# A change to a kernel

A Trainium2 kernel in raw Bass. Each change is traced through the code before it is run; then its result is given, and at the end why.

## The inputs

From the reference program:

~~~python
D_MODEL = 1024
BATCH = 1
SEQ = 256
DEPTH = 2
PLE_DIM = 256
ROPE_THETA = 500000.0
NORM_EPS = 1e-6
Q_BLOCK = 128
DA_HEADS = 4
DA_DQK = 64
DA_DV = 2 * DA_DQK
DA_ROT = DA_DQK // 4
SSD_HEADS = 8
SSD_HEADDIM = 64
SSD_DINNER = SSD_HEADS * SSD_HEADDIM
SSD_GROUPS = 2
SSD_DSTATE = 128
SSD_CONV = 4
SSD_CHUNK = 128
SSD_CONV_DIM = SSD_DINNER + 2 * SSD_GROUPS * SSD_DSTATE
GLA_HEADS = 4
GLA_DK = 64
GLA_DV = 128
GLA_GATE_RANK = 16
GLA_GATE_NORMALIZER = 16.0
GLA_CHUNK = 64
DA_WIDTH = DA_HEADS * DA_DV
GLA_WIDTH = GLA_HEADS * GLA_DV
MIX_WIDTH = DA_WIDTH + SSD_DINNER + GLA_WIDTH
D_FF = -(-8 * D_MODEL // (3 * 256)) * 256
IN_SIZES = (
    DA_HEADS * 2 * DA_DQK,
    DA_HEADS * 2 * DA_DQK,
    DA_WIDTH,
    SSD_DINNER,
    SSD_CONV_DIM,
    SSD_HEADS,
    GLA_HEADS * GLA_DK,
    GLA_HEADS * GLA_DK,
    GLA_WIDTH,
    GLA_WIDTH,
    GLA_GATE_RANK,
)
IN_COLS = sum(IN_SIZES)
IN_SPLITS = tuple(int(v) for v in np.cumsum(IN_SIZES)[:-1])
DEPTH_2 = 4
def setup_inputs(seed=0):
    out = dict(first_inputs(seed))
    for name, value in second_inputs(seed + 1).items():
        if name != "x":
            out[name + "_2"] = value
    return out
def setup_inputs(seed=0):
    import zlib
    import numpy as np
    out = dict(_drawn_inputs(seed))
    spreads = {}
    factors = {'da_q_norm': 5.793,
     'da_k_norm': 5.641,
     'da_lambda_q1': 4.074,
     'da_lambda_k2': 3.647,
     'da_sub_norm': 5.756,
     'ssd_conv_b': 2.928,
     'ssd_norm': 4.26,
     'gla_b_gate': 8.0,
     'gla_norm': 7.303,
     'ffn_norm': 3.312,
     'norm_gain_2': 7.431,
     'moba_qk_gain_2': 8.0,
     'swa_qk_gain_2': 8.0,
     'swa_sinks_2': 200.0}
    for name, (base, spread) in spreads.items():
        noise = np.random.default_rng([zlib.crc32(name.encode()), seed]).standard_normal(out[name].shape)
        drawn = base * np.exp(spread * noise) if base else spread * noise
        out[name] = __import__('jax').numpy.asarray(drawn.astype(out[name].dtype))
    for name, factor in factors.items():
        out[name] = (out[name] * factor).astype(out[name].dtype)
    return out
~~~

## The kernel

This version passes the check below. Parts that the changes do not touch are left out, as marked.

~~~python
import math
from contextlib import ExitStack
import numpy as np
import concourse.bass as bass
from concourse import mybir
F32 = mybir.dt.float32
F32R = mybir.dt.float32r
BF16 = mybir.dt.bfloat16
I32 = mybir.dt.int32
ALU = mybir.AluOpType
ACT = mybir.ActivationFunctionType
AX = mybir.AxisListType.X
P = 128
D = 1024
KT = D // P
S = 256
# ... lines 17 to 19 left out
DEPTH = 2
# ... lines 21 to 28 left out
TWO_PI_PARTS = (6.28125, 0.0019340515136718750, 1.2556659146e-06)
def constants():
    p = np.arange(P)
    q = np.arange(P)
    ident = np.eye(P)
# ... lines 34 to 53 left out
    ang = (np.arange(S, dtype=np.float32)[None, :] * inv2[p % 32][:, None]).astype(np.float32)
    cos2, sin2 = np.cos(ang.astype(np.float64)), np.sin(ang.astype(np.float64))
    inv1 = (np.float32(500000.0) ** (-np.arange(0, 16, 2, dtype=np.float32) / np.float32(16))).astype(np.float32)
    inv = np.where(p % 64 < 16, inv1[p % 8], 0.0)[:, None]
# ... lines 58 to 60 left out
    at, cols = {}, 0
    for name, a in parts.items():
        at[name] = (cols, cols + a.shape[1])
        cols += a.shape[1]
    return np.concatenate([a.astype(np.float32) for a in parts.values()], 1), at
ATT_STEP = dict(v_copied=1, pv_done=1, y_ready=1, scores=2, qk_ready=1, y_high=1)
NORMED = dict(qk_sq=1, qk_ss=1, qk_rs=1, qk_n=1, qk_rot=1, negmax=2, exps=2)
KINDS = {
    "da": dict(ATT_STEP, **NORMED, p_ready=1, p_tr=1, pt_ready=1, y_sq=1, y_ss=1, y_rs=1, y_whole=1),
    "moba": dict(ATT_STEP, **NORMED, p_ready=2, p_tr=2, pt_ready=2),
# ... lines 71 to 77 stand in the diff
ADA_SLOTS = 4
ADA_BLOCK = ADA_SLOTS * P
ADA_BLOCKS = 6 * D // ADA_BLOCK
SLOT_MIX, SLOT_PLE, SLOT_ADA, SLOT_FF, SLOT_SMALL = 0, 2, 4, 8, 11
N_SLOTS = 15
# ... lines 83 to 89 left out
def schedule():
    phases, at = [], {}
    def phase(kind, counts, **more):
        phases.append((kind, dict(at), more))
        for k, v in counts.items():
            at[k] = at.get(k, 0) + v
# ... lines 96 to 115 left out
        counts.update(high2=0, unit_done2=0)
        phase("att", counts, att=kind, n=n, **more)
    def add(**more):
        phase("add", dict(x_ready=4), **more)
    def ffn(ada=None, **more):
        counts = dict(silu_ready=NF, mid=NF, mid_high=NF, mid_ready=NF, up_done=NF, down_done=NF,
                      w_high=3 * NF - 2, **slots(SLOT_FF, [NF - 1, NF - 1, NF]))
        if ada is not None:
            counts.update(ada_sums=ADA_BLOCKS, ada_stored=ADA_BLOCKS, **slots(SLOT_ADA, [ADA_BLOCKS] * ADA_SLOTS))
        start = dict(at)
        phase("ffn", counts, ada=ada, **more)
        return start
# ... lines 128 to 133 stand in the diff
        for g in range(2):
            phase("gla", dict(GLA, **slots(SLOT_MIX, [1] * 8), **slots(SLOT_SMALL + 1, [1])), layer=l, g=g)
        add(gate=None, last=("slot7", 1))
        norm(gain=("ffn", l), split="ffn", layer=l, stack=1)
        ada_at = ffn(ada=l, layer=l, stack=1)
        add(gate=None, last=("down_done", 0))
        phase("ada_units", {}, ada=l, start=ada_at)
        phase("ple", dict(ple_t=1, ple_tc=1, ple_s=KT, ple_d=KT, x_ready=4,
# ... lines 142 to 145 left out
        kind = ("sb", "moba", "swa")[l % 3]
# ... lines 147 to 149 left out
        attention(kind, 8, layer=l)
        if ada_at:
            phase("ada_end", {}, ada=l + 1, start=ada_at)
        add(gate=(l, 2), last=("unit_done3", 0))
# ... lines 154 to 158 left out
        add(gate=(l, 5), last=("down_done", 0))
    phase("store", dict())
    return phases
def two_stacks(nc, a, table_dram, cols, out):
    phases = schedule()
    ctx = ExitStack()
    with ctx:
        ctx.enter_context(nc.allow_non_contiguous_dma(reason="small parameters"))
        def sb(name, shape, dt=F32):
            return ctx.enter_context(nc.sbuf_tensor(name, shape, dt))
        const = sb("const", [P, table_dram.shape[1]])
# ... lines 170 to 176 left out
        pcol = sb("pcol", [P, 4, P])
        ada_bias = pcol[:, 2:4, :]
        lam_in = sb("lam_in", [P, DEPTH, 4, 64])
        lam_tmp = sb("lam_tmp", [P, DEPTH, 2, 64])
        lam = sb("lam", [P, DEPTH, 4])
        neg_lam = sb("neg_lam", [P, DEPTH])
        da_gain = sb("da_gain", [P, DEPTH])
        dt_bias = sb("dt_bias", [P, DEPTH, 8])
        a_neg = sb("a_neg", [P, DEPTH, 8])
        wg2 = sb("wg2", [16, DEPTH, 256])
        sinks = sb("sinks", [P, 16])
        a_log = sb("a_log", [P, DEPTH, 8])
        skip_all = sb("skip_all", [P, DEPTH, 8])
        skip = sb("skip", [P, DEPTH, 4])
        c_act = sb("c_act", [P, KT])
        mod = sb("mod", [P, DEPTH_2, ADA_TILES])
        mod_gain = sb("mod_gain", [P, DEPTH_2, 2, KT])
        pos_i = sb("pos_i", [P, S], I32)
        cos1 = sb("cos1", [P, S])
        sin1 = sb("sin1", [P, S])
        rs = sb("rs", [P, S])
# ... lines 198 to 200 left out
        ang, turns = qk[:, 0:256], qk[:, 256:512]
        ang2 = qkc[:, 0:256]
        ce, xdt = qk, qkc.rearrange("p (t h d) -> p t h d", t=TT, h=4)
        prow = sq2[:, :].rearrange("p (n c) -> p n c", n=4)
# ... lines 205 to 217 left out
        ysq = sb("ysq", [P, 512])
        ada_part, ada_rows = qkc, ysq
        conv, xbc = (x_rows[:, n, :].rearrange("p (j s) -> p j s", j=4) for n in range(2))
        z_sb = sb("z_sb", [P, 2, S])
# ... lines 222 to 242 left out
        acc = ctx.enter_context(nc.psum_tensor("acc", [P, KT, S], F32))
        bank = ctx.enter_context(nc.psum_tensor("bank", [P, 4, 512], F32))
        names = sorted({k for _, at, _ in phases for k in at if not k.startswith(("slot", "extra", "high", "unit_done"))})
        sem = {k: ctx.enter_context(nc.semaphore(k)) for k in names}
        slot_full = [ctx.enter_context(nc.semaphore(f"slot_full{n}")) for n in range(N_SLOTS)]
        slot_used = [ctx.enter_context(nc.semaphore(f"slot_used{n}")) for n in range(N_SLOTS)]
        slot_high = [ctx.enter_context(nc.semaphore(f"slot_high{n}")) for n in range(SLOT_FF)]
        unit_done = [ctx.enter_context(nc.semaphore(f"unit_done{n}")) for n in range(SLOT_FF)]
        loaded = ctx.enter_context(nc.semaphore("loaded"))
# ... lines 252 to 254 left out
        params_turned = ctx.enter_context(nc.semaphore("params_turned"))
        params_ready = ctx.enter_context(nc.semaphore("params_ready"))
        x_turned = ctx.enter_context(nc.semaphore("x_turned"))
        rows_ready = ctx.enter_context(nc.semaphore("rows_ready"))
        small_ready = ctx.enter_context(nc.semaphore("small_ready"))
        small_exp = ctx.enter_context(nc.semaphore("small_exp"))
        cact_ready = ctx.enter_context(nc.semaphore("cact_ready"))
        rope_ready = ctx.enter_context(nc.semaphore("rope_ready"))
        reduced = ctx.enter_context(nc.semaphore("reduced"))
        stored = ctx.enter_context(nc.semaphore("stored"))
        def C(name, lo=0, hi=None):
            b, e = cols[name]
            return const[:, b + lo:(e if hi is None else b + hi)]
        def B(n, lo=0, hi=512):
            return bank[:, n, lo:hi]
# ... lines 270 to 279 left out
        CONV_B, C_ROW, SSD_G = 96, 112, 120
        CONV_W, B_GATE, GLA_G, DA_SUB, DA_Q, DA_K, MOBA_G, SWA_G = 0, 64, 68, 70, 72, 74, 76, 78
# ... lines 282 to 285 left out
        def rows(n, lo, hi):
# ... lines 287 to 292 left out
        loads = [
# ... lines 294 to 322 left out
        def _(sp):
# ... lines 324 to 334 left out
            for kind, at, ph in phases:
# ... lines 336 to 339 left out
                if kind == "att":
# ... lines 341 to 364 left out
                    else:
# ... lines 366 to 374 left out
                        last = ph["n"] - 1
# ... lines 376 to 398 left out
                elif kind == "ffn":
# ... lines 400 to 416 left out
                    with sp.Fori(0, NF // 2 - 1) as i:
                        cols = [sp.snap((2 * i + b) * P + P) for b in range(2)]
                        rows = [sp.snap((2 * i + b) * P) for b in range(2)]
# ... lines 420 to 446 left out
        def _(pe):
            for n in range(N_SLOTS):
                pe.sem_inc(slot_used[n], 1)
            def wk(n, k):
                return wslot[:, n, P * k:P * k + P]
            def feature_tile(n, dst, uses, at=None):
                pe.wait_ge(slot_full[n], uses)
                for k in range(KT):
                    if at is not None:
                        pe.wait_ge(sem["h_ready"], at + k + 1)
                    mm = pe.matmul(dst, wk(n, k), hT[:, k, :], start=(k == 0), stop=(k == KT - 1))
                mm.then_inc(slot_used[n], 1)
                return mm
            def token_tiles(n, dst, uses):
# ... lines 461 to 464 left out
                mm.then_inc(slot_used[n], 1)
# ... lines 466 to 469 left out
            def ada_sum(at, block):
                s = SLOT_ADA + ADA_SLOTS - 1
                pe.wait_ge(slot_used[s], at.get(f"slot{s}", 0) + block + 2)
# ... lines 473 to 478 left out
            def split_tile(n, part, dst, ready, first=None):
                pe.wait_ge(slot_used[n], ready)
# ... lines 481 to 493 left out
            def add_out(n, y, tiles=range(KT), free=True):
                for m in tiles:
                    mm = pe.matmul(acc[:, m, :], wk(n, m), y, start=False, stop=False, skip_group_check=True)
                if free:
                    mm.then_inc(slot_used[n], 1)
            pe.wait_ge(consts_ready, 1)
            pe.wait_ge(x_loaded, 32)
            ident = C("ident")
            for m in range(KT):
                for t in range(TT):
                    mm = pe.transpose(acc[:, m, P * t:P * t + P], x_rows[:, t, P * m:P * m + P], ident)
# ... lines 505 to 511 stand in the diff
                n = ph["n"]
                g = lambda k: at.get(k, 0)
                normed = att != "sb"
# ... lines 515 to 557 left out
                def proj_v(i, t):
                    if t == 0:
                        loads = 32 if att == "swa" else 16
                        pe.wait_ge(slot_full[2], 16 * (g("slot2") + g("extra2")) + loads * (i + 1))
                        if isinstance(i, int):
                            pe.wait_ge(sem["h_ready"], g("h_ready"))
# ... lines 564 to 571 left out
                def out_sums(i):
                    pe.wait_ge(sem["y_sq"], g("y_sq") + i + 1)
                    pe.matmul(B(2, 0, 256), C("ones"), ysq[:, 0:256], start=True, stop=True).then_inc(sem["y_ss"], 1)
                def out(i):
                    pe.wait_ge(slot_used[3], g("slot3") + i + 2)
                    pe.wait_ge(sem["y_ready"], g("y_ready") + i + 1)
                    split_out(PART_DOWN).then_inc(unit_done[3], 1)
                def whole(i, first, prior):
# ... lines 580 to 611 left out
                last = n - 1
# ... lines 613 to 618 left out
            for kind, at, ph in phases:
                g = lambda k: at.get(k, 0)
                full = lambda n: 16 * (g(f"slot{n}") + g(f"extra{n}") + 1)
                if kind == "norm":
                    for k in range(KT):
                        if k % 2 == 0:
                            pe.wait_ge(sem["squares"], g("squares") + k // 2 + 1)
                        mm = pe.matmul(B(0, 0, 256), C("ones"), sqT[:, k, :], start=(k == 0), stop=(k == KT - 1))
                    mm.then_inc(sem["sumsq"], 1)
                    clear_acc()
# ... lines 629 to 636 stand in the diff
                    for t in range(TT):
                        for k in range(KT):
# ... lines 639 to 646 stand in the diff
                    for t in range(TT):
                        for h in range(4):
                            i = 4 * t + h
                            mm = pe.matmul(B(t, P * h, P * h + P), da[:, i:i + 1].broadcast_to([P, P]), C("upto"),
                                           start=True, stop=True)
                    mm.then_inc(sem["ssd_cum"], 1)
                    pe.wait_ge(sem["ssd_act"], g("ssd_act") + 1)
                    for t in range(TT):
                        for j in range(2):
                            mm = pe.transpose(B(2, 256 * t + P * j, 256 * t + P * j + P), xbc[:, j, P * t:P * t + P], ident)
                    mm.then_inc(sem["ssd_xtok"], 1)
                    pe.wait_ge(sem["ssd_cumc"], g("ssd_cumc") + 1)
                    pe.transpose(B(3, 128, 256), xbc[:, 2, 0:P], ident)
                    for t in range(TT):
# ... lines 661 to 666 stand in the diff
                    pe.wait_ge(sem["ssd_m"], g("ssd_m") + 1)
                    pe.wait_ge(sem["ssd_stc"], g("ssd_stc") + 1)
                    for h in range(4):
                        j, r = h // 2, slice(64 * (h % 2), 64 * (h % 2) + 64)
                        for t in range(TT):
                            mm = pe.matmul(bank[r, 2, 256 * j + P * t:256 * j + P * t + P], xdt[:, t, h, :],
                                           mt[:, t, P * h:P * h + P], start=True, stop=(t == 0))
# ... lines 674 to 683 stand in the diff
                        add_out(6 + j, y_sb[:, 256 * j:256 * j + 256])
                elif kind == "gla":
                    gg = ph["g"]
                    pe.wait_ge(slot_full[SLOT_SMALL + 1], full(SLOT_SMALL + 1))
                    for k in range(KT):
# ... lines 689 to 696 stand in the diff
                    for n in range(2):
                        token_tiles(2 + n, lambda t: B(1, 256 * t + P * n, 256 * t + P * n + P), full(2 + n))
                    for n in range(2):
                        feature_tile(4 + n, B(2, 256 * n, 256 * n + 256), full(4 + n))
                    pe.wait_ge(sem["gla_kee"], g("gla_kee") + 1)
                    pe.wait_ge(sem["gla_ev"], g("gla_ev") + 1)
                    for t in range(TT):
                        mm = pe.transpose(B(2, P * t, P * t + P), qkc[:, P * t:P * t + P], ident)
# ... lines 705 to 714 left out
                    for c in range(3):
                        t, r = c // 2, slice(64 * (c % 2), 64 * (c % 2) + 64)
                        for hh in range(2):
                            d = slice(64 * hh, 64 * hh + 64)
                            dst = bank[d, 3, 0:P] if c == 1 else bank[d, 2, 256 + 64 * c:384 + 64 * c]
# ... lines 720 to 735 left out
                    pe.matmul(B(2), C("ones"), ysq[:, :], start=True, stop=True).then_inc(sem["gla_ss"], 1)
                    pe.wait_ge(sem["gla_yn"], g("gla_yn") + 1)
                    for j in range(2):
                        pe.wait_ge(slot_full[6 + j], full(6 + j))
                        add_out(6 + j, y_sb[:, 256 * j:256 * j + 256])
                elif kind == "ffn":
                    ada = ph["ada"]
                    def up(f, b, first=False):
                        for n in range(2):
                            s = SLOT_FF + n
                            pe.wait_ge(slot_used[s], g(f"slot{s}") + f + 1)
# ... lines 747 to 782 left out
                elif kind == "ple":
# ... lines 784 to 791 left out
                    def ple_tile(i, b, reused):
# ... lines 793 to 799 left out
                        mm.then_inc(slot_used[s], 1)
# ... lines 801 to 805 left out
                        mm.then_inc(slot_used[s], 1)
# ... lines 807 to 819 left out
        def _(act):
            act.dma_start(x_rows[:, :, :], a["x"][0].rearrange("(t p) d -> p t d", p=P)).then_inc(x_loaded, 16)
            act.dma_start(const[:, :], table_dram).then_inc(x_loaded, 16)
            for dst, src in loads:
                act.dma_start(dst, src).then_inc(loaded, 16)
            def copy(dst, src):
                return act.activation(dst, src, ACT.Copy)
            def inverse_root(dst, src, n):
                act.activation(dst, src, ACT.Ln, scale=1.0 / n, bias=epst[:, 0:1])
                act.drain()
                return act.activation(dst, dst, ACT.Exp, scale=-0.5)
            def log_one_plus_exp(tmp, src, scale=1.0):
                act.activation(tmp, src, ACT.Abs, scale=scale)
                act.drain()
                act.activation(tmp, tmp, ACT.Exp, scale=-1.0)
                act.drain()
                return act.activation(tmp, tmp, ACT.Ln, bias=1.0)
# ... lines 837 to 851 stand in the diff
                act.wait_ge(slot_full[n], loads)
                copy(w_hi[:, part, :], wslot[:, n, :]).then_inc(slot_high[n], 1)
            def unit_loads(at, att, n, i):
                return 16 * (at.get(f"slot{n}", 0) + at.get(f"extra{n}", 0)) + (32 if att == "swa" and n == 1 else 16) * (i + 1)
            def attention(ph, at):
# ... lines 857 to 860 left out
                def whole(i, prior, more=True):
# ... lines 862 to 867 left out
                    if prior is not None:
                        for hh in range(heads):
                            if att == "sb":
                                act.wait_ge(sem["sb_la"], g("sb_la") + 2 * prior + hh + 1)
                                act.activation(pt[:, hh, :], pr[:, hh, :], ACT.Exp).then_inc(sem["sb_exp"], 1)
# ... lines 873 to 878 left out
                    if prior is not None:
                        act.wait_ge(sem["pv_done"], g("pv_done") + prior + 1)
                        if att == "da":
                            act.activation(ysq[:, 0:256], B(1, 0, 256), ACT.Square).then_inc(sem["y_sq"], 1)
                        else:
                            copy(y_hi[:, 0:256], B(3, 0, 256)).then_inc(sem["y_high"], 1)
                    if i is not None:
                        act.wait_ge(slot_used[2], g("slot2") + i + 2)
                        copy(v_sb[:, :, 0:P], B(1, 256, 512).rearrange("p (t d) -> p t d", t=TT)).then_inc(sem["v_copied"], 1)
                    if prior is not None and att == "da":
                        act.wait_ge(sem["y_ss"], g("y_ss") + prior + 1)
                        inverse_root(rs[:, :], B(2, 0, 256), P).then_inc(sem["y_rs"], 1)
# ... lines 891 to 920 left out
            def high(n, part, loads):
                act.wait_ge(slot_full[n], loads)
                copy(w_hi[:, part, :], wslot[:, n, :]).then_inc(sem["w_high"], 1)
            for kind, at, ph in phases:
                g = lambda k: at.get(k, 0)
                if kind == "norm":
# ... lines 927 to 938 left out
                    inverse_root(rs[:, :], B(0, 0, 256), D).then_inc(sem["rstd"], 1)
                    if ph["split"]:
                        gain = ph["gain"]
                        for k in range(KT):
                            if gain[0] == "two":
                                act.wait_ge(sem["h_scaled"], g("h_scaled") + k + 1)
                                c = 24 * gain[2] + k
                                ins = act.activation(h_hi[:, k, :], sqT[:, k, :], ACT.Identity, bias=mod[:, gain[1], c:c + 1])
                            else:
# ... lines 948 to 953 stand in the diff
                    act.wait_ge(sem["ssd_u"], g("ssd_u") + 1)
                    act.activation(dts[:, 1, :], dts[:, 0, :], ACT.Abs)
                    act.drain()
                    act.activation(dts[:, 2, :], dts[:, 1, :], ACT.Exp, scale=-1.0)
# ... lines 958 to 966 stand in the diff
                    act.activation(dif[:, 0, :], dif[:, 0, :], ACT.Exp).then_inc(sem["ssd_dec"], 1)
# ... lines 968 to 973 stand in the diff
                    inverse_root(rs[:, :], B(3, 0, 256), 256).then_inc(sem["ssd_rs"], 1)
                elif kind == "gla":
                    act.wait_ge(slot_used[SLOT_SMALL + 1], g(f"slot{SLOT_SMALL + 1}") + 2)
# ... lines 977 to 980 left out
                    act.activation(sq2[:, 0:256], rs2[:, 0:256], ACT.Exp, scale=1.0 / 16)
                    act.activation(sq2[:, 256:512], rs2[:, 0:256], ACT.Exp, scale=-1.0 / 16)
                    act.wait_ge(sem["gla_ked"], g("gla_ked") + 1)
                    act.activation(qkn[:, 256:512], rs2[:, 256:512], ACT.Exp, scale=1.0 / 16).then_inc(sem["gla_e"], 1)
                    act.wait_ge(slot_used[3], g("slot3") + 2)
                    copy(v_sb[:, :, :], B(1).rearrange("p (t d) -> p t d", t=TT))
                    act.wait_ge(slot_used[5], g("slot5") + 2)
                    act.activation(silu_g[:, :, :], B(2).rearrange("p (j s) -> p j s", j=2), ACT.Silu).then_inc(sem["gla_ev"], 1)
# ... lines 989 to 994 left out
                elif kind == "ffn":
                    act.preload_act_table(ACT.Silu)
                    def step(f, b, more=True, first=False):
# ... lines 998 to 1002 left out
                        act.activation(silu_g[:, b, :], B(b, 0, 256), ACT.Silu).then_inc(sem["silu_ready"], 1)
# ... lines 1004 to 1015 left out
                elif kind == "ple":
# ... lines 1017 to 1021 left out
                    with act.Fori(0, KT // 2) as i:
                        for b in range(2):
                            s = SLOT_PLE + b
                            act.wait_ge(slot_used[s], g(f"slot{s}") + i + 2)
# ... lines 1026 to 1028 left out
        def _(dve):
            def stt(out, x, scalar, y, op0=ALU.mult, op1=ALU.mult):
                return dve.scalar_tensor_tensor(out=out, in0=x, scalar=scalar, in1=y, op0=op0, op1=op1)
            dve.memset(zero[:, :], 0.0)
            dve.memset(epst[:, :], EPS)
            dve.memset(attm[:, :, :], 0.0).then_inc(consts_ready, 1)
            dve.wait_ge(x_turned, 1)
            for q in range(4):
# ... lines 1037 to 1079 stand in the diff
                   .then_inc(slot_used[n], 1)
            def attention(ph, at):
                att, n, l = ph["att"], ph["n"], ph["layer"]
                g = lambda k: at.get(k, 0)
                mix_low = lambda n, part, i: low_of(n, part, g(f"high{n}") + i + 1)
                if att != "sb":
                    gains = qk_gains(att, l)
                    cos, sin = (cos1[:, :], sin1[:, :]) if att == "da" else (C("cos2"), C("sin2"))
                    mask = C("window") if att == "swa" else C("causal")
                def end_softmax(i):
                    if att == "sb":
# ... lines 1091 to 1094 left out
                        for hh in range(2):
                            dve.wait_ge(sem["sb_exp"], g("sb_exp") + 2 * i + hh + 1)
                            dve.tensor_tensor(pt[:, hh, :], pt[:, hh, :], C("past"), ALU.mult).then_inc(sem["pt_ready"], 1)
# ... lines 1098 to 1106 left out
                    for hh in range(1 if att == "da" else 2):
                        dve.tensor_scalar(pr[:, hh, 0:128], pr[:, hh, 0:128], rinv[:, 2 * hh:2 * hh + 1], None, ALU.mult)
                        last = dve.tensor_scalar(pr[:, hh, 128:384], pr[:, hh, 128:384], rinv[:, 2 * hh + 1:2 * hh + 2],
                                                 None, ALU.mult)
                        if att != "da":
                            last.then_inc(sem["p_ready"], 1)
# ... lines 1113 to 1117 left out
                def out_low(i):
                    dve.wait_ge(sem["y_high"], g("y_high") + i + 1)
                    dve.tensor_tensor(y_lo[:, 0:256], y_sb[:, 0:256] if att == "da" else B(3, 0, 256), y_hi[:, 0:256],
                                      ALU.subtract).then_inc(sem["y_ready"], 1)
                def end_da(i):
                    dve.wait_ge(sem["y_rs"], g("y_rs") + i + 1)
                    stt(y_sb[:, 0:256], B(1, 0, 256), da_gain[:, l:l + 1], rs[:, :]).then_inc(sem["y_whole"], 1)
                def whole(i, prior, more=True):
# ... lines 1126 to 1128 left out
                    if i is not None and att != "sb":
                        dve.wait_ge(sem["qk_rs"], g("qk_rs") + i + 1)
                        stt(qkn[:, 0:256], B(0, 0, 256), gains[0], rs2[:, 0:256])
                        stt(qkn[:, 256:512], B(0, 256, 512), gains[1], rs2[:, 256:512]).then_inc(sem["qk_n"], 1)
# ... lines 1133 to 1192 left out
            def ada_unit(at, ada, i, n, waits):
                s = SLOT_ADA + n
                for j in range(2):
# ... lines 1196 to 1200 left out
                    if k == 0:
                        last = dve.tensor_scalar(ada_part[:, :], w, c, None, ALU.mult)
                    else:
                        if k == KT - 1 and waits:
                            ada_store(at, ada, i - 1)
                        last = stt((ada_rows if k == KT - 1 else ada_part)[:, :], w, c, ada_part[:, :], ALU.mult, ALU.add)
                last.then_inc(slot_used[s], 1)
# ... lines 1208 to 1213 left out
            def low(n, part, count):
                dve.wait_ge(sem["w_high"], count)
                dve.tensor_tensor(w_lo[:, part, :], wslot[:, n, :], w_hi[:, part, :], ALU.subtract).then_inc(slot_used[n], 1)
            for kind, at, ph in phases:
                g = lambda k: at.get(k, 0)
                if kind == "norm":
# ... lines 1220 to 1227 left out
                    dve.wait_ge(sem["rstd"], g("rstd") + 1)
                    shifted = gain[0] == "two"
                    shift = lambda k: mod[:, gain[1], 24 * gain[2] + k:24 * gain[2] + k + 1]
                    def h_low(k):
# ... lines 1232 to 1234 left out
                        else:
                            ins = dve.tensor_tensor(h_lo[:, k, :], hT[:, k, :], h_hi[:, k, :], ALU.subtract)
                        ins.then_inc(sem["h_parts"], 1)
                    for k in range(KT + 2):
                        if k < KT:
                            stt((sqT if shifted else hT)[:, k, :], xT[:, k, :], w[:, k:k + 1], rs[:, :])\
                                .then_inc(sem["h_scaled" if shifted else "h_ready"], 1)
                        if k >= 2:
                            h_low(k - 2)
# ... lines 1244 to 1249 stand in the diff
                    l, gr = ph["layer"], ph["g"]
                    tile_of = (2 * gr, 2 * gr + 1, 4 + gr, 6 + gr)
                    wcol = lambda w, j: pcol[:, 1, 32 * l + 8 * w + tile_of[j]:32 * l + 8 * w + tile_of[j] + 1]
                    for half in range(2):
                        dve.wait_ge(slot_used[1 + 2 * half], g(f"slot{1 + 2 * half}") + 2)
                        for w in range(3, -1, -1):
                            for j in (2 * half, 2 * half + 1):
                                src = B(half, 256 * (j % 2), 256 * (j % 2) + 256)
                                if w == 3:
                                    cb = CONV_B + 8 * l + tile_of[j]
                                    last = dve.tensor_scalar(conv[:, j, :], src, wcol(3, j), pcol[:, 0, cb:cb + 1], ALU.mult, ALU.add)
                                else:
                                    lag = 3 - w
                                    last = stt(conv[:, j, lag:S], src[:, 0:S - lag], wcol(w, j), conv[:, j, lag:S], ALU.mult, ALU.add)
                            if w:
                                dve.drain()
                    last.then_inc(sem["ssd_conv"], 1)
                    u, ab, e, ln, m, dt, lost, da = (dts[:, n, :] for n in range(8))
                    dve.wait_ge(slot_used[SLOT_SMALL], g(f"slot{SLOT_SMALL}") + 2)
                    halves4 = lambda ap: ap.rearrange("p (t h) -> p t h", t=TT)
                    dve.tensor_tensor(halves4(u), halves4(B(3, 0, 8)), per_tile(dt_bias[:, l, 4 * gr:4 * gr + 4], 2), ALU.add)\
                       .then_inc(sem["ssd_u"], 1)
                    dve.drain()
                    dve.tensor_scalar(m, u, 0.0, None, ALU.max)
                    dve.wait_ge(sem["ssd_ln"], g("ssd_ln") + 1)
# ... lines 1275 to 1284 left out
                    dve.tensor_tensor(halves4(da), halves4(dt), per_tile(a_neg[:, l, 4 * gr:4 * gr + 4], 2), ALU.mult)\
                       .then_inc(sem["ssd_da"], 1)
                    dve.wait_ge(sem["ssd_cum"], g("ssd_cum") + 1)
                    dve.tensor_copy(cum[:, :], B(3, 16, 24)).then_inc(sem["ssd_cumc"], 1)
# ... lines 1289 to 1291 left out
                    for t in range(TT):
                        for h in range(4):
                            last = dve.tensor_scalar(dif[:, t, P * h:P * h + P], B(t, P * h, P * h + P),
                                                     cum[:, 4 * t + h:4 * t + h + 1], 0.0, ALU.subtract, ALU.min)
                        last.then_inc(sem["ssd_dif"], 1)
                    dve.wait_ge(sem["ssd_xtok"], g("ssd_xtok") + 1)
# ... lines 1298 to 1303 left out
                    dve.wait_ge(sem["ssd_cb"], g("ssd_cb") + 1)
                    dve.tensor_copy(b_tok[:, :], B(3, 128, 256))
                    dve.tensor_tensor(cbm[:, :, :], B(3, 256, 512).rearrange("p (t s) -> p t s", t=TT),
                                      per_tile(C("upto"), TT), ALU.mult).then_inc(sem["ssd_xe"], 1)
# ... lines 1308 to 1312 left out
                    dve.tensor_tensor(four(ce[:, :]), four(ce[:, :]), per_tile(xbc[:, 3, P:S], 4), ALU.mult)\
                       .then_inc(sem["ssd_m"], 1)
                    dve.wait_ge(sem["ssd_st"], g("ssd_st") + 1)
                    dve.tensor_copy(prev[:, :], B(3, 256, 512)).then_inc(sem["ssd_stc"], 1)
                    dve.wait_ge(sem["ssd_y"], g("ssd_y") + 1)
                    for j in range(2):
                        c = 2 * gr + j
# ... lines 1320 to 1325 stand in the diff
                    for j in range(2):
                        c = SSD_G + 4 * l + 2 * gr + j
                        y = y_sb[:, 256 * j:256 * j + 256]
                        last = stt(y, y, pcol[:, 0, c:c + 1], rs[:, :])
                    last.then_inc(sem["ssd_yn"], 1)
                elif kind == "gla":
# ... lines 1332 to 1335 left out
                    dve.tensor_scalar(u, B(3, 256, 512), pcol[:, 1, c:c + 1], None, ALU.add).then_inc(sem["gla_u"], 1)
# ... lines 1337 to 1342 left out
                    dve.tensor_tensor_scan(bc, C("keep"), ls, 0.0, ALU.mult, ALU.add).then_inc(sem["gla_scan"], 1)
                    dve.drain()
                    chunks = lambda ap: ap.rearrange("p (c s) -> p c s", c=4)
                    dve.tensor_tensor(chunks(rs2[:, 256:512]), chunks(bc)[:, :, 63:64].broadcast_to([P, 4, 64]), chunks(bc),
                                      ALU.subtract).then_inc(sem["gla_ked"], 1)
                    dve.wait_ge(sem["gla_e"], g("gla_e") + 1)
                    dve.wait_ge(slot_used[1], g("slot1") + 2)
# ... lines 1350 to 1355 left out
                    for r in (0, 64):
                        view = lambda ap: ap[r:r + 64].rearrange("p h (t s) -> p h t s", t=TT)[:, :, :, r:r + 64]
                        tri = C("tri64")[r:r + 64].unsqueeze(1).unsqueeze(1).broadcast_to([64, 2, TT, 64])
                        last = dve.tensor_tensor(view(attm[:, :, :]), view(bank[:, 0:2, 0:256]), tri, ALU.mult)
                    last.then_inc(sem["gla_attm"], 1)
# ... lines 1361 to 1372 left out
                elif kind == "add":
                    last, freed = ph["last"]
                    done = slot_used[int(last[4:])] if last[:4] == "slot" else \
                        unit_done[int(last[9:])] if last[:4] == "unit" else sem[last]
                    dve.wait_ge(done, g(last) + freed)
                    for q in range(4):
                        if ph["gate"] is None:
                            last = dve.tensor_tensor(xT[:, 2 * q:2 * q + 2, :], xT[:, 2 * q:2 * q + 2, :],
                                                     acc[:, 2 * q:2 * q + 2, :], ALU.add)
                        else:
                            l, part = ph["gate"]
                            for m in (2 * q, 2 * q + 1):
                                last = stt(xT[:, m, :], acc[:, m, :], mod[:, l, 8 * part + m:8 * part + m + 1], xT[:, m, :],
# ... lines 1386 to 1433 left out
                elif kind == "store":
                    dve.wait_ge(x_turned, 2)
                    for t in range(TT):
                        last = dve.tensor_copy(x_rows[:, t, :], acc[:, 4 * t:4 * t + 4, :].rearrange("p m s -> p (m s)"))
# ... lines 1438 to 1443 left out
def kernel(**inputs):
# ... lines 1445 to 1454 left out
    table, cols = constants()
    table_dram = nc.inline_tensor(table, "table").ap()
# ... lines 1457 to 1460 left out
~~~

## The check

Each version is built for the chip and then run in the instruction-level simulator with its race detector on. The run must end, and the outputs must be finite and agree with the reference within bounds. A version can fail by a data race, a semaphore race, a deadlock, NaN or inf, wrong values, a read of memory that it has not written, or a refusal by the build. The simulator fills memory that was never written with NaN and refuses most reads of bytes that still belong to an earlier tile.

## Change 1, to the kernel above

~~~diff
--- before.py
+++ after.py
@@ -71,7 +71,7 @@
     "swa": dict(ATT_STEP, **NORMED, p_ready=2, p_tr=2, pt_ready=2),
     "sb": dict(ATT_STEP, s_read=2, sb_log=2, sb_spm=2, sb_later=2, sb_la=2, sb_exp=2, pt_ready=2),
 }
-SSD = dict.fromkeys("""ssd_conv ssd_u ssd_ln ssd_da ssd_act ssd_cum ssd_cumc ssd_xtok ssd_cb ssd_xe ssd_st
+SSD = dict.fromkeys("""ssd_z ssd_conv ssd_u ssd_ln ssd_da ssd_act ssd_cum ssd_cumc ssd_xtok ssd_cb ssd_xe ssd_st
                        ssd_m ssd_stc ssd_y ssd_yg ssd_sq ssd_ss ssd_rs ssd_yn""".split(), 1) | dict(ssd_dif=2, ssd_dec=2)
 GLA = dict.fromkeys("""gla_lr gla_pgk gla_u gla_ls gla_scan gla_ked gla_e gla_ev gla_dec gla_kee gla_tr gla_kt gla_att
                        gla_attm gla_states gla_st gla_o gla_sq gla_ss gla_rs gla_yn""".split(), 1)
@@ -128,6 +128,8 @@
     phase("setup", dict(x_ready=4))
     for l in range(DEPTH):
         norm(gain=("attn", l), split="att", att="da")
+        if l == 0:
+            phase("setup_2", {})
         attention("da", 4, layer=l)
         for g in range(2):
             phase("ssd", dict(SSD, **slots(SLOT_MIX, [1] * 8), **slots(SLOT_SMALL, [1])), layer=l, g=g)
@@ -505,7 +507,7 @@
             mm.then_inc(x_turned, 1)
             pe.wait_ge(loaded, 16 * len(loads))
             for n, rows in enumerate((P, N_B, 96, 96)):
-                mm = pe.transpose(B(0, P * n, P * n + rows), prow[0:rows, n, :], const[0:rows, cols["ident"][0]:cols["ident"][0] + rows])
+                mm = pe.transpose(B(2, P * n, P * n + rows), prow[0:rows, n, :], const[0:rows, cols["ident"][0]:cols["ident"][0] + rows])
             mm.then_inc(params_turned, 1)
             def attention(ph, at, first_h):
                 att = ph["att"]
@@ -629,8 +631,9 @@
                 elif kind == "att":
                     attention(ph, at, True)
                 elif kind == "ssd":
-                    for n in range(2):
-                        mm = feature_tile(n, B(0, 256 * n, 256 * n + 256), full(n))
+                    if ph["g"] == 0:
+                        for n in range(2):
+                            feature_tile(n, B(0, 256 * n, 256 * n + 256), full(n))
                     for n in range(2):
                         feature_tile(2 + n, B(1, 256 * n, 256 * n + 256), full(2 + n))
                     pe.wait_ge(slot_full[SLOT_SMALL], full(SLOT_SMALL))
@@ -639,8 +642,6 @@
                             mm = pe.matmul(B(3, 4 * t, 4 * t + 4), hT[:, k, P * t:P * t + P], wsmall[:, 0, 4 * k:4 * k + 4],
                                            start=(k == 0), stop=(k == KT - 1))
                     mm.then_inc(slot_used[SLOT_SMALL], 1)
-                    for n in range(2):
-                        feature_tile(4 + n, B(2, 256 * n, 256 * n + 256), full(4 + n))
                     pe.wait_ge(sem["ssd_da"], g("ssd_da") + 1)
                     da = dts[:, 7, :]
                     pe.matmul(B(3, 16, 24), C("upto"), da, start=True, stop=True)
@@ -661,6 +662,9 @@
                         mm = pe.matmul(B(3, 256 + P * t, 384 + P * t), xbc[:, 2, P * t:P * t + P], xbc[:, 3, P * t:P * t + P],
                                        start=True, stop=True)
                     mm.then_inc(sem["ssd_cb"], 1)
+                    pe.wait_ge(sem["ssd_dif"], g("ssd_dif") + 1)
+                    for n in range(2):
+                        feature_tile(4 + n, B(0, 256 * n, 256 * n + 256), full(4 + n))
                     pe.wait_ge(sem["ssd_xe"], g("ssd_xe") + 1)
                     pe.matmul(B(3, 256, 512), b_tok[:, :], xe[:, :, :].rearrange("p h d -> p (h d)"), start=True, stop=True)\
                         .then_inc(sem["ssd_st"], 1)
@@ -674,10 +678,13 @@
                         mm = pe.matmul(bank[r, 2, 256 * j + P:256 * j + 256], prev[:, 64 * h:64 * h + 64],
                                        ce[:, P * h:P * h + P], start=False, stop=True)
                     mm.then_inc(sem["ssd_y"], 1)
+                    pe.wait_ge(sem["ssd_z"], g("ssd_z") + 1)
+                    feature_tile(0, B(0, 0, 256), full(0) + 16)
                     pe.wait_ge(sem["ssd_sq"], g("ssd_sq") + 1)
                     for j in range(2):
                         mm = pe.matmul(B(3, 0, 256), C("ones"), ysq[:, 256 * j:256 * j + 256], start=(j == 0), stop=(j == 1))
                     mm.then_inc(sem["ssd_ss"], 1)
+                    feature_tile(1, B(0, 256, 512), full(1) + 16)
                     pe.wait_ge(sem["ssd_yn"], g("ssd_yn") + 1)
                     for j in range(2):
                         pe.wait_ge(slot_full[6 + j], full(6 + j))
@@ -689,8 +696,9 @@
                         mm = pe.matmul(bank[0:16, 3, 0:256], wsmall[:, 1, 16 * k:16 * k + 16], hT[:, k, :],
                                        start=(k == 0), stop=(k == KT - 1))
                     mm.then_inc(slot_used[SLOT_SMALL + 1], 1)
-                    for n in range(2):
-                        feature_tile(n, B(0, 256 * n, 256 * n + 256), full(n))
+                    if gg == 1:
+                        for n in range(2):
+                            feature_tile(n, B(0, 256 * n, 256 * n + 256), full(n))
                     pe.wait_ge(sem["gla_lr"], g("gla_lr") + 1)
                     pe.matmul(B(3, 256, 512), wg2[0:16, ph["layer"], P * gg:P * gg + P], qkc[0:16, 0:256],
                               start=True, stop=True).then_inc(sem["gla_pgk"], 1)
@@ -837,15 +845,6 @@
             def load_p(l):
                 act.dma_start(p_rows[:, :, :], a["p"][l, 0].rearrange("(t p) d -> p t d", p=P)).then_inc(p_loaded, 16)
             LN_EXP = "natural_log_exp_and_others"
-            act.preload_act_table_set(LN_EXP)
-            act.wait_ge(small_ready, 1)
-            act.activation(lam[:, :, 2:4], lam[:, :, 0:2], ACT.Exp)
-            act.activation(a_neg[:, :, :], a_log[:, :, :], ACT.Exp).then_inc(small_exp, 1)
-            act.wait_ge(rope_ready, 1)
-            act.activation(sin1[:, :], turns[:, :], ACT.Sin)
-            act.activation(cos1[:, :], ang2[:, :], ACT.Sin).then_inc(rope_ready, 1)
-            act.wait_ge(params_ready, 1)
-            act.activation(c_act[:, :], pcol[:, 0, C_ROW:SSD_G], ACT.Silu).then_inc(cact_ready, 1)
             act.wait_ge(x_turned, 1)
             load_p(0)
             def mix_high(n, part, loads):
@@ -948,6 +947,16 @@
                                 act.wait_ge(sem["h_ready"], g("h_ready") + k + 1)
                                 ins = copy(h_hi[:, k, :], hT[:, k, :])
                             ins.then_inc(sem["h_high"], 1)
+                elif kind == "setup_2":
+                    act.wait_ge(small_ready, 1)
+                    act.activation(lam[:, :, 2:4], lam[:, :, 0:2], ACT.Exp)
+                    act.activation(a_neg[:, :, :], a_log[:, :, :], ACT.Exp).then_inc(small_exp, 1)
+                    act.wait_ge(rope_ready, 1)
+                    act.activation(sin1[:, :], turns[:, :], ACT.Sin)
+                    act.activation(cos1[:, :], ang2[:, :], ACT.Sin).then_inc(rope_ready, 1)
+                    act.wait_ge(params_ready, 1)
+                    act.activation(c_act[:, :], pcol[:, 0, C_ROW:SSD_G], ACT.Silu).then_inc(cact_ready, 1)
+                    act.preload_act_table_set(LN_EXP)
                 elif kind == "att":
                     attention(ph, at)
                 elif kind == "ssd":
@@ -958,9 +967,7 @@
                     act.drain()
                     act.activation(dts[:, 3, :], dts[:, 2, :], ACT.Ln, bias=1.0).then_inc(sem["ssd_ln"], 1)
                     act.wait_ge(sem["ssd_conv"], g("ssd_conv") + 1)
-                    act.activation(xbc[:, :, :], conv[:, :, :], ACT.Silu)
-                    act.wait_ge(slot_used[5], g("slot5") + 2)
-                    act.activation(z_sb[:, :, :], B(2).rearrange("p (j s) -> p j s", j=2), ACT.Silu).then_inc(sem["ssd_act"], 1)
+                    act.activation(xbc[:, :, :], conv[:, :, :], ACT.Silu).then_inc(sem["ssd_act"], 1)
                     act.preload_act_table_set(LN_EXP)
                     act.wait_ge(sem["ssd_dif"], g("ssd_dif") + 1)
                     act.activation(wexp[:, :], wend[:, :], ACT.Exp)
@@ -968,6 +975,10 @@
                     act.wait_ge(sem["ssd_dif"], g("ssd_dif") + 2)
                     act.activation(dif[:, 1, :], dif[:, 1, :], ACT.Exp)
                     act.activation(ce[:, :], B(1), ACT.Exp).then_inc(sem["ssd_dec"], 1)
+                    act.preload_act_table(ACT.Silu)
+                    act.wait_ge(slot_used[5], g("slot5") + 2)
+                    act.activation(z_sb[:, :, :], B(0).rearrange("p (j s) -> p j s", j=2), ACT.Silu).then_inc(sem["ssd_z"], 1)
+                    act.preload_act_table_set(LN_EXP)
                     act.wait_ge(sem["ssd_yg"], g("ssd_yg") + 1)
                     act.activation(ysq[:, :], y_sb[:, :], ACT.Square).then_inc(sem["ssd_sq"], 1)
                     act.wait_ge(sem["ssd_ss"], g("ssd_ss") + 1)
@@ -1037,43 +1048,8 @@
                 dve.tensor_copy(xT[:, 2 * q:2 * q + 2, :], acc[:, 2 * q:2 * q + 2, :]).then_inc(sem["x_ready"], 1)
             dve.wait_ge(params_turned, 1)
             for n, r in enumerate((P, N_B, 96, 96)):
-                last = dve.tensor_copy(pcol[:, n, 0:r], B(0, P * n, P * n + r))
+                last = dve.tensor_copy(pcol[:, n, 0:r], B(2, P * n, P * n + r))
             last.then_inc(params_ready, 1)
-            dve.wait_ge(loaded, 16 * len(loads))
-            dve.tensor_tensor(lam_tmp[:, :, :, :], lam_in[:, :, 0::2, :], lam_in[:, :, 1::2, :], ALU.mult)
-            dve.drain()
-            dve.tensor_reduce(lam[:, :, 0:2], lam_tmp[:, :, :, :], AX, ALU.add).then_inc(small_ready, 1)
-            dve.wait_ge(small_exp, 1)
-            for l in range(DEPTH):
-                init = 0.8 - 0.6 * math.exp(-0.3 * l)
-                stt(neg_lam[:, l:l + 1], lam[:, l, 3:4], init, lam[:, l, 2:3], ALU.subtract, ALU.subtract)
-                dve.tensor_scalar(da_gain[:, l:l + 1], pcol[:, 1, DA_SUB + l:DA_SUB + l + 1], 1.0 - init, None, ALU.mult)
-            dve.tensor_scalar(a_neg[:, :, :], a_neg[:, :, :], -1.0, None, ALU.mult)
-            for half in range(2):
-                r = slice(64 * half, 64 * half + 64)
-                dve.tensor_copy(skip[r, :, :], skip_all[r, :, half::2])
-            dve.tensor_copy(ang[:, :], pos_i[:, :])
-            dve.drain()
-            dve.tensor_scalar(ang[:, :], ang[:, :], C("inv"), None, ALU.mult)
-            dve.drain()
-            for quarter, dst in ((0.0, turns), (0.25, ang2)):
-                whole = rs
-                dve.tensor_scalar(whole[:, :], ang[:, :], 0.5 / math.pi, quarter, ALU.mult, ALU.add)
-                dve.drain()
-                dve.tensor_scalar(whole[:, :], whole[:, :], 12582912.0, None, ALU.add)
-                dve.drain()
-                dve.tensor_scalar(whole[:, :], whole[:, :], -12582912.0, None, ALU.add)
-                dve.drain()
-                stt(dst[:, :], whole[:, :], -TWO_PI_PARTS[0], ang[:, :], ALU.mult, ALU.add)
-                for part in TWO_PI_PARTS[1:]:
-                    dve.drain()
-                    stt(dst[:, :], whole[:, :], -part, dst[:, :], ALU.mult, ALU.add)
-                dve.drain()
-                dve.tensor_scalar(dst[:, :], dst[:, :], 2 * math.pi * quarter, 3.1415925, ALU.add, ALU.min)
-                dve.drain()
-                last = dve.tensor_scalar(dst[:, :], dst[:, :], -3.1415925, None, ALU.max)
-            last.then_inc(rope_ready, 1)
-            dve.wait_ge(rope_ready, 2)
             def low_of(n, part, count):
                 dve.wait_ge(slot_high[n], count)
                 dve.tensor_tensor(w_lo[:, part, :], wslot[:, n, :], w_hi[:, part, :], ALU.subtract)\
@@ -1244,6 +1220,42 @@
                     if shifted and ph["split"] == "att":
                         for k in range(KT):
                             dve.tensor_scalar(hT[:, k, :], sqT[:, k, :], shift(k), None, ALU.add).then_inc(sem["h_ready"], 1)
+                elif kind == "setup_2":
+                    dve.wait_ge(loaded, 16 * len(loads))
+                    dve.tensor_tensor(lam_tmp[:, :, :, :], lam_in[:, :, 0::2, :], lam_in[:, :, 1::2, :], ALU.mult)
+                    dve.drain()
+                    dve.tensor_reduce(lam[:, :, 0:2], lam_tmp[:, :, :, :], AX, ALU.add).then_inc(small_ready, 1)
+                    dve.wait_ge(small_exp, 1)
+                    for l in range(DEPTH):
+                        init = 0.8 - 0.6 * math.exp(-0.3 * l)
+                        stt(neg_lam[:, l:l + 1], lam[:, l, 3:4], init, lam[:, l, 2:3], ALU.subtract, ALU.subtract)
+                        dve.tensor_scalar(da_gain[:, l:l + 1], pcol[:, 1, DA_SUB + l:DA_SUB + l + 1], 1.0 - init, None, ALU.mult)
+                    dve.tensor_scalar(a_neg[:, :, :], a_neg[:, :, :], -1.0, None, ALU.mult)
+                    for half in range(2):
+                        r = slice(64 * half, 64 * half + 64)
+                        dve.tensor_copy(skip[r, :, :], skip_all[r, :, half::2])
+                    dve.tensor_copy(ang[:, :], pos_i[:, :])
+                    dve.drain()
+                    dve.tensor_scalar(ang[:, :], ang[:, :], C("inv"), None, ALU.mult)
+                    dve.drain()
+                    for quarter, dst in ((0.0, turns), (0.25, ang2)):
+                        whole = ysq[:, 0:256]
+                        dve.tensor_scalar(whole, ang[:, :], 0.5 / math.pi, quarter, ALU.mult, ALU.add)
+                        dve.drain()
+                        dve.tensor_scalar(whole, whole, 12582912.0, None, ALU.add)
+                        dve.drain()
+                        dve.tensor_scalar(whole, whole, -12582912.0, None, ALU.add)
+                        dve.drain()
+                        stt(dst[:, :], whole, -TWO_PI_PARTS[0], ang[:, :], ALU.mult, ALU.add)
+                        for part in TWO_PI_PARTS[1:]:
+                            dve.drain()
+                            stt(dst[:, :], whole, -part, dst[:, :], ALU.mult, ALU.add)
+                        dve.drain()
+                        dve.tensor_scalar(dst[:, :], dst[:, :], 2 * math.pi * quarter, 3.1415925, ALU.add, ALU.min)
+                        dve.drain()
+                        last = dve.tensor_scalar(dst[:, :], dst[:, :], -3.1415925, None, ALU.max)
+                    last.then_inc(rope_ready, 1)
+                    dve.wait_ge(rope_ready, 2)
                 elif kind == "att":
                     attention(ph, at)
                 elif kind == "ssd":
@@ -1320,6 +1332,7 @@
                         stt(y_sb[:, 256 * j:256 * j + 256], xbc[:, j, :], skip[:, l, c:c + 1], B(2, 256 * j, 256 * j + 256),
                             ALU.mult, ALU.add)
                     dve.drain()
+                    dve.wait_ge(sem["ssd_z"], g("ssd_z") + 1)
                     dve.tensor_tensor(y_sb[:, :], y_sb[:, :], z_sb[:, :, :].rearrange("p j s -> p (j s)"), ALU.mult)\
                        .then_inc(sem["ssd_yg"], 1)
                     dve.wait_ge(sem["ssd_rs"], g("ssd_rs") + 1)
~~~

### Trace

1. Hunks in order.
 - `SSD` gains `ssd_z`, one new semaphore.
 - `schedule` adds phase `setup_2` with empty counts after the first norm.
 - Parameter transposes move from bank 0 to bank 2 (PE); the matching DVE copies into `pcol` move too.
 - PE `ssd`: tiles 0 and 1 into bank 0 only for `g == 0`; tiles 4 and 5 move behind `ssd_dif` and go to bank 0 instead of bank 2; after `ssd_y`, tiles 0 and 1 of the following phase are made early with `full(n) + 16`.
 - PE `gla`: tiles 0 and 1 only for `gg == 1`.
 - ACT: setup (lam, a_neg, sin/cos, c_act) moves to `setup_2`; `ssd_act` fires after `xbc`; `z_sb` comes after `ssd_dec` from `B(0)` and fires `ssd_z`.
 - DVE: setup moves to `setup_2`, scratch `whole` becomes `ysq[:, 0:256]` instead of `rs`; the gate multiply waits for `ssd_z`.

2. Names and counts. `names` is collected from the `at` dictionaries, and phases after the first `ssd` carry `ssd_z`, so `sem["ssd_z"]` exists. Each ssd phase increments it once (ACT) against a count of 1. `setup_2` adds nothing to `at`, so later thresholds stand. Printed PE branches have no arm for `setup_2`, so it passes through as `setup` does.

3. Slot 0 and 1 counts over one layer. Let slot0 be G at ssd g=0; `slot_used[0]` is then G+1 because of the initial `pe.sem_inc(slot_used[n], 1)`.
 - ssd 0 consumes twice: G+2, then G+3. ssd 1 consumes once: G+4. gla 0 consumes none. gla 1 consumes once: G+5. Four phases count four, so the total agrees.
 - DVE in ssd 1 waits `slot_used[1] >= (G+1)+2 = G+3`, met by the early tile. In gla 0 it waits for (G+2)+2 = G+4, met by the early tile of ssd 1. In gla 1 it waits for G+5, met by that phase's own tile.
 - The early tile in ssd 0 waits `full(0) + 16`, which is 16*(G+extra+2), exactly the value that ssd 1's own `full(0)` would have. The same holds from ssd 1 to gla 0. The right weights are read.

4. Can the early tile hang on its load? The second load of slot 0 needs the first use, which occurs before it. PE waits for that load before `add_out(6 + j)` releases slots 6 and 7. If SP loaded ssd 1's slot 6 before slot 0, there would be a cycle. The SP loading lines for these phases are left out; with slots taken in ascending order, ssd 0's own loads are already issuable from the prior phase's releases and slots 0 and 1 of the next come first. No printed line makes a cycle. Slots 4 and 5 are now released later, but still ahead of the early tiles on PE.

5. Bank 0 inside ssd. `cum` broadcasts go to `B(t, ...)`, t = 0 being bank 0. DVE reads it in the `dif` loop; the t=0 pass ends with `last.then_inc(sem["ssd_dif"], 1)`. Does PE overwrite it too soon? PE now waits `ssd_dif >= g+1`, where the count is 2 per phase, so t=0 is done. DVE then reads bank 1 only, and ACT's `ce` reads `B(1)`. `wexp` reads `wend` in SBUF, and ACT starts it behind the same `ssd_dif` value. The DVE lines after `ssd_xtok` are partly left out; the printed ones read banks 2 and 3. The z tiles in bank 0 are clear of the printed readers.

6. Order round z. PE order: `ssd_cb`, wait `ssd_dif`, z tiles, wait `ssd_xe`. DVE's `dif` needs `ssd_cum`, which PE signalled earlier, and `ssd_xe` needs `ssd_cb` and `ssd_xtok`, also earlier. ACT does `ssd_dec`, then waits `slot_used[5] >= g+2`, then writes `z_sb` and fires `ssd_z`. DVE reaches the `ssd_z` wait after `ssd_y`, which does not depend on z. ACT's `ssd_yg` wait follows `ssd_z`. There is no cycle.
 `z_sb` in ssd 1 is overwritten after that phase's `ssd_dif`, which DVE issues after `ssd_rs` and `ssd_yn` of ssd 0, behind its gate multiply. The earlier reader is ordered.

7. Early tiles against z in bank 0. PE waits `ssd_z >= g+1` before `feature_tile(0, B(0, 0, 256), ...)`, so ACT's whole-bank read is complete. Then nothing printed reads or writes bank 0 until DVE's conv in ssd 1 (or the q/k reads of gla 0). In ssd 1 PE first writes bank 1 and bank 3; the next bank 0 write is `cum`, behind `ssd_da`, which DVE signals after the conv reads. In gla 0, PE writes bank 3, bank 1 and bank 2 before `gla_kee`. The early result survives. The left-out gla lines before attention scores cannot be shown, but the scores need q from DVE first.

8. Bank 2. Without z there, the `xtok` transposes are its first writers. In ssd 1, DVE's read of `B(2, ...)` for y precedes `ssd_yg`, and PE later waited `ssd_yn`. Ordered. `ssd_act` now covers `xbc` only, and the transposes read only `xbc`. In ssd 0, bank 2's earlier reader is the attention's `inverse_root` on `B(2, 0, 256)`; PE used to write bank 2 even earlier in this phase, and the present wait on `ssd_act` puts ACT's later work behind that read, in strict FIFO order.

9. Moved parameter transposes. DVE copies `B(2, ...)` to `pcol`, while PE's norm writes bank 0: different banks, no collision. `clear_acc` follows the wait on `squares`, so it stays behind the squares. Attention's PE work waits on normalised h, which DVE produces after the `pcol` copies; a bank 2 overwrite is therefore ordered. `prow` lies in `sq2`; ACT waits `params_ready` in `setup_2` before any attention work of its own.

10. Setup scratch. `ang` and `turns` lie in `qk`, `ang2` in `qkc`; the first norm's printed lines use `sqT`, `hT`, `h_hi`, `h_lo`, `rs`. DVE leaves with `rope_ready >= 2` after ACT's sine reads, so its later writes to `qk`/`qkc` are ordered. `ysq` has no earlier printed user, and ACT's `Square` into it comes after `pv_done`. ACT and DVE handshake: `small_ready`, `small_exp`, `rope_ready` 1, then 2, in the same order on both sides. `epst` for the first `inverse_root` was written ahead of `consts_ready`, which PE awaited before `x_turned`.

11. Does the first norm read anything that setup made? `("attn", 0)` is not a "two" gain, so `mod` is not read. Its `w` is built in left-out lines. If it lies in `pcol`, DVE reads as a pointer scalar what DVE copied shortly before, with the old intervening `dve.drain()` calls now moved behind. The Trainium skill warns that a `[P,1]` scalar can be read stale after the directly preceding DVE write, and that a semaphore or one intervening DVE op removes it. Between them stands `dve.wait_ge(sem["rstd"], ...)`; its chain (squares from `x_ready`, sum, root) does not formally contain the last `pcol` copy. Whether the left-out lines drain or add a DVE operation cannot be told. In time the chain crosses three engines, so values should be good; only a strict same-engine race rule would object. This stays open as a risk.

12. Table sets: removing the early `preload_act_table_set(LN_EXP)` alters when tables load. By the Trainium skill, a compiler pass puts a load before every activation needing one. `Silu` for z is preceded by its preload, and LN_EXP is restored before the later root.

13. Weighing. Slot arithmetic closes exactly, bank 0's three successive uses are guarded by `ssd_dif`, `ssd_z` and `ssd_da`, and no wait cycle appears. The riskiest new access is the early `feature_tile(0, B(0, 0, 256), full(0) + 16)`, closed by `pe.wait_ge(sem["ssd_z"], g("ssd_z") + 1)`. The remaining doubt is the DVE read of gains after the `pcol` copies, a possible data race. The forecast is a pass.

Verdict before the run: it passes the check (chance of passing: 69 in 100).

### Result

The version failed with a data race.

~~~text
RaceCondition: Single-core race (core 0)
READ(pcol) without proper synchronization with prior op WRITE(pcol) which is DVE instruction #8, but this READ is only synchronized with DVE instructions through #7.
Prior Instruction I-9096 : DVE TensorCopy wait:S[params_turned]>=1 out=[dt.float32@pcol_set:[[512, 128], [1, 128]]] in=[dt.float32@bank_set+1024:[[2048, 128], [1, 128]]] 
Current Instruction I-9105 : DVE TensorScalarPtr wait:S[rstd]>=1 out=[dt.float32@hT_set:[[2048, 128], [1, 256]]] in=[dt.float32@xT_set:[[2048, 128], [1, 256]], dt.float32@pcol_set:[[512, 128], [1, 1]], dt.float32@rs_set:[[256, 128], [1, 256]]] op0=AluOpType.mult reverse0=False op1=AluOpType.mult reverse1=False apply_transpose=False is_tensor_scalar_addr=False is_scalar_tensor_tensor=True is_tensor_tensor_scan=False negate_second_output=False  update:S[h_ready]++1
~~~

## Trying a fix

Step 11 found this fault. DVE instruction #8, I-9096, is the first pcol copy, and I-9105 is the norm's stt with a pcol gain. rstd covers DVE only through #7, the last xT copy. The repair must restore a DVE completion point after all four copies.

~~~diff
--- before.py
+++ after.py
@@ -1051,4 +1051,5 @@
                 last = dve.tensor_copy(pcol[:, n, 0:r], B(2, P * n, P * n + r))
             last.then_inc(params_ready, 1)
+            dve.drain()
             def low_of(n, part, count):
                 dve.wait_ge(slot_high[n], count)
~~~

The drain stands after all four pcol copies and before the first norm, so every later DVE read of pcol, including da_gain in setup_2, follows their completion. It changes no semaphore count and waits only for DVE work whose PE input is already signalled, so it brings no cycle. What remains is a second fault hidden behind the first, most likely in the early slot 0 and 1 tiles or the SP load order, which is left out. Chance of passing: 82 in 100.

The patched version passed the check.

The run confirms that one `dve.drain()` after the four copies ends the reported race and that no fault hidden behind it stops this check; the patched version was not run on a chip. The patch gives the reported pair an order and keeps the whole change. The try asked for more than the message does: the reported read takes the first column of `pcol`, which the first copy wrote, and the `da_gain` read already stood behind a drain in `setup_2`. A `dve.wait_ge(params_ready, 1)` at the same place would name the same order, but was not run.

## Why change 1 failed

The rule, from the message, is that DVE program order alone does not count as synchronization. In the passing kernel the setup block, with its `dve.drain()` calls and `dve.wait_ge(rope_ready, 2)`, stood between copies and norm.

On a chip, the Trainium skill measured a stale [P,1] scalar only with consecutive ops and says one intervening DVE op removes it. Three copies and the `rstd` wait lie between this pair, so likely only the checker objects; not run.

The trace in hindsight. Step 11 reached the pair and step 13 kept it as the remaining doubt, but the forecast discounted it: "In time the chain crosses three engines, so values should be good; only a strict same-engine race rule would object." The check runs a race detector, so elapsed time orders nothing there.

Counting the seven DVE instructions ahead of the copies would have shown where the `rstd` chain stops. The moved block took every printed drain between copies and norm with it, which step 11 noticed without concluding that the pair was now unordered for the detector.

Step 13 called the early `feature_tile(0, B(0, 0, 256), full(0) + 16)` the riskiest new access; the run failed at the `pcol` pair instead. The patched version needed one drain there and nothing else, so the slot counts of step 3 and the bank 0 guards of steps 5 and 7 hold under the check.

To carry over. When a block of DVE work with drains is moved away from between a DVE write and a DVE read of the same bytes, trace the reader's semaphore chain to the last DVE instruction it covers, and count a write beyond that, with no drain between it and the read, as a race for this checker.
